# Two gated attention layers, gated linear attention and a convolutional feed-forward block

A Trainium2 kernel in Tile, and a series of changes to it. Each change is traced through the code, then its result is given.

The kernel runs 1024 tokens through two layers that join causal-free attention with a spatial gating branch, then through a gated linear attention stage and a feed-forward block with a three-tap convolution. The large weights arrive as [128, 1024] chunks through `Weights`, which loads them in list order and splits each into a high and a low F32R part, so that three matmuls per contraction step stand for one fp32 product. `Norms` normalises token blocks and turns them on the TensorEngine into the two `hT` halves, kept in the tags `X0` and `X1`, which the attention stage also reuses for `XA` and `XB`. SBUF pools are opened as two stacks, left and right, and every tile waits for the release of the tile that held its bytes. The TensorEngine runs in program order under `manual_schedule`, as do the Vector and Scalar engines in the closing loop; all other ordering comes from tracked dependencies and slot releases.

## The inputs

The reference program's inputs, by name, type and shape:

~~~text
x: float32 [1, 1024, 1024]
w_in: float32 [2, 1024, 2816]
w_out: float32 [2, 1024, 1024]
pre_g: float32 [2, 1024]
post_g: float32 [2, 1024]
ln_a_g: float32 [2, 512]
ln_a_b: float32 [2, 512]
spatial_w: float32 [2, 8, 128, 128]
spatial_b: float32 [2, 8, 128]
q_norm_g: float32 [2, 64]
k_norm_g: float32 [2, 64]
l0_norm1_2: float32 [1024]
l0_gla_w_in_2: float32 [1024, 3088]
l0_gla_w_alpha_up_2: float32 [16, 512]
l0_gla_b_alpha_2: float32 [512]
l0_gla_out_norm_2: float32 [1024]
l0_gla_w_out_2: float32 [1024, 1024]
l0_norm2_2: float32 [1024]
l0_ffn_w_up_2: float32 [1024, 5632]
l0_ffn_conv_w_2: float32 [3, 5632]
l0_ffn_conv_b_2: float32 [5632]
l0_ffn_w_down_2: float32 [2816, 1024]
l1_norm1_2: float32 [1024]
l1_rwkv_mu_2: float32 [6, 1024]
l1_rwkv_w_rkv_2: float32 [3, 1024, 1024]
l1_rwkv_w0_2: float32 [1024]
l1_rwkv_w1_2: float32 [1024, 64]
l1_rwkv_w2_2: float32 [64, 1024]
l1_rwkv_a0_2: float32 [1024]
l1_rwkv_a1_2: float32 [1024, 64]
l1_rwkv_a2_2: float32 [64, 1024]
l1_rwkv_g1_2: float32 [1024, 128]
l1_rwkv_g2_2: float32 [128, 1024]
l1_rwkv_k_k_2: float32 [1024]
l1_rwkv_k_a_2: float32 [1024]
l1_rwkv_r_k_2: float32 [1024]
l1_rwkv_gn_g_2: float32 [1024]
l1_rwkv_gn_b_2: float32 [1024]
l1_rwkv_w_out_2: float32 [1024, 1024]
l1_norm2_2: float32 [1024]
l1_ffn_w_up_2: float32 [1024, 5632]
l1_ffn_conv_w_2: float32 [3, 5632]
l1_ffn_conv_b_2: float32 [5632]
l1_ffn_w_down_2: float32 [2816, 1024]
l2_norm1_2: float32 [1024]
l2_sb_w_qkv_2: float32 [1024, 3072]
l2_sb_w_out_2: float32 [1024, 1024]
l2_norm2_2: float32 [1024]
l2_ffn_w_up_2: float32 [1024, 5632]
l2_ffn_conv_w_2: float32 [3, 5632]
l2_ffn_conv_b_2: float32 [5632]
l2_ffn_w_down_2: float32 [2816, 1024]
l3_norm1_2: float32 [1024]
l3_ml_w_in_2: float32 [1024, 3080]
l3_ml_b_if_2: float32 [8]
l3_ml_out_norm_2: float32 [1024]
l3_ml_w_out_2: float32 [1024, 1024]
l3_norm2_2: float32 [1024]
l3_ffn_w_up_2: float32 [1024, 5632]
l3_ffn_conv_w_2: float32 [3, 5632]
l3_ffn_conv_b_2: float32 [5632]
l3_ffn_w_down_2: float32 [2816, 1024]
final_norm_2: float32 [1024]
~~~

## The kernel

This version passes the check below.

~~~python
from contextlib import ExitStack
import numpy as np
import concourse.bass as bass
import concourse.tile as tile
from concourse import mybir
F32 = mybir.dt.float32
F32R = mybir.dt.float32r
U32 = mybir.dt.uint32
AF = mybir.ActivationFunctionType
ALU = mybir.AluOpType
AX = mybir.AxisListType
PSUM = bass.MemoryType.PSUM
DRAM = bass.MemoryType.DRAM
EPS = 1e-6
NT = 8
KT = 8
FT = 22
N_WARM = 20
def build(tc, a):
    nc = tc.nc
    seq = [0]
    def T(pool, shape, tag, dt=F32, bufs=None):
        seq[0] += 1
        return pool.tile(shape, dt, tag=tag, name=f"{tag}_{seq[0]}", bufs=bufs)
    def opened(stack, name, side="left"):
        return stack.enter_context(tc.tile_pool(name=name, bufs=1, side=side, reuse_waits="tile"))
    def opened_psum(stack, name):
        return stack.enter_context(tc.tile_pool(name=name, bufs=1, space=PSUM, reuse_waits="tile"))
    def tt(out, in0, in1, op, eng=None):
        (eng or nc.vector).tensor_tensor(out=out, in0=in0, in1=in1, op=op)
    def stt(out, in0, scalar, in1, op0, op1):
        nc.vector.scalar_tensor_tensor(out=out, in0=in0, scalar=scalar, in1=in1, op0=op0, op1=op1)
    def mm(out, lhsT, rhs, start, stop):
        nc.tensor.matmul(out, lhsT, rhs, start=start, stop=stop)
    def act(out, in_, func, **kw):
        nc.scalar.activation(out=out, in_=in_, func=func, **kw)
    def load(out, in_):
        nc.sync.dma_start(out=out, in_=in_)
    def split(hi, lo, src, on_act=False):
        if on_act:
            nc.scalar.copy(hi, src)
        else:
            nc.vector.tensor_copy(hi, src)
        tt(lo, src, hi, ALU.subtract)
    top = ExitStack()
    top.enter_context(tc.manual_schedule(engines={mybir.EngineType.PE}))
    cst = opened(top, "cst")
    dram = top.enter_context(tc.tile_pool(name="dram", bufs=1, space=DRAM))
    ident = T(cst, [128, 128], "ident")
    load(ident, a["cst"][:, 0:128])
    identr = T(cst, [128, 128], "identr", F32R)
    nc.vector.tensor_copy(identr, ident)
    nhalf = T(cst, [128, 8], "nhalf")
    nc.vector.memset(nhalf, -0.5)
    def rstd_of(ss, n=1):
        v = T(cst, [128, n], f"ve{n}", bufs=4)
        nc.vector.tensor_scalar(out=v, in0=ss, scalar1=EPS, scalar2=None, op0=ALU.add)
        r = T(cst, [128, n], f"rs{n}", bufs=4)
        tt(r, v, nhalf[:, 0:n], ALU.pow, nc.gpsimd)
        return r
    def bcast(p, src, n, tag, bufs=1):
        t = T(p, [128, n], tag, bufs=bufs)
        load(t, src.broadcast_to([128, n]))
        return t
    xpool = opened(top, "xpool")
    def big(i, dt=F32R):
        return T(xpool, [128, 8192], f"X{i}", dt)
    def hT_half(i):
        return big(i).rearrange("p (s k t) -> p s k t", s=2, k=KT)
    class Weights:
        def __init__(self, names, p, p5, n5):
            self.p, self.p5, self.n5 = p, p5, n5
            self.chunks = [a[m][i] for m in names for i in range(a[m].shape[0])]
            self.done = []
            self.at = 0
        def get(self, n=1, ahead=4, on_act=False):
            i, self.at = self.at, self.at + n
            self.fill(ahead, on_act)
            return self.done[i:i + n]
        def fill(self, ahead, on_act=False):
            while len(self.done) < min(self.at + ahead, len(self.chunks)):
                i = len(self.done)
                raw = T(self.p, [128, 1024], "raw", bufs=2)
                load(raw, self.chunks[i])
                if i < self.n5 and (i - self.n5) % 8 > 2:
                    w = T(self.p5, [128, 2, 1024], "w5", F32R, bufs=5)
                else:
                    w = T(self.p, [128, 2, 1024], "w", F32R, bufs=3)
                split(w[:, 0], w[:, 1], raw, on_act)
                self.done.append(w)
    def to_T(src, dst, c0, ps_pool, n, k0=0):
        for j in range(0, n, 4):
            ps = T(ps_pool, [128, 4, 128], "tr", bufs=2)
            for k in range(4):
                nc.tensor.transpose(ps[:, k], src[:, (j + k) * 128:(j + k + 1) * 128], ident)
            split(dst[:, 0, k0 + j:k0 + j + 4, c0:c0 + 128],
                  dst[:, 1, k0 + j:k0 + j + 4, c0:c0 + 128], ps, on_act=True)
    def norm_scale(xt, xn, g, junk=None):
        ss = T(cst, [128, 1], "ss", bufs=4)
        act(xn if junk is None else junk, xt, AF.Square, scale=1.0 / 32, accum_out=ss)
        r = rstd_of(ss)
        stt(xn, xt, r, g, ALU.mult, ALU.mult)
    def steps3(ps, L, R, ks, first, last):
        for k in ks:
            mm(ps, L(k, 0), R(k, 0), k == first, False)
            mm(ps, L(k, 0), R(k, 1), False, False)
            mm(ps, L(k, 1), R(k, 0), False, k == last)
    def mm3(ps, L, R, n):
        steps3(ps, L, R, range(n), 0, n - 1)
    def stat(hT, t):
        h, c = hT[t // 4], (t % 4) * 128
        return lambda k, s: h[:, s, k, c:c + 128]
    def wcols(ws, ncol):
        per = 1024 // ncol
        v = [w.rearrange("p s (k c) -> p s k c", c=ncol) for w in ws]
        return lambda k, s: v[k // per][:, s, k % per, :]
    def tok(src, t):
        return src[t * 128:(t + 1) * 128, :]
    class Norms:
        def __init__(self, src, g, tile=None, ps_pool=None, ahead=2):
            self.src, self.g, self.tile, self.ps, self.ahead = src, g, tile, ps_pool, ahead
            self.raw, self.ready, self.at, self.hT = [], [], 0, []
        def fetch(self, xt=None):
            xt = self.tile("xt") if xt is None else xt
            load(xt, tok(self.src, len(self.raw)))
            self.raw.append(xt)
        def start(self, xn=None, junk=None):
            t = len(self.ready)
            if t < NT:
                if t == len(self.raw):
                    self.fetch()
                xn = self.tile("xn") if xn is None else xn
                norm_scale(self.raw[t], xn, self.g, junk)
                self.ready.append(xn)
        def turn(self, j):
            if self.at % 4 == 0 and j == 0:
                self.hT.append(hT_half(self.at // 4))
            t = self.at
            to_T(self.ready[t][:, 512 * j:], self.hT[t // 4], (t % 4) * 128, self.ps, 4, 4 * j)
            self.at += j
        def next(self):
            if self.at == NT:
                return
            while len(self.ready) < min(NT, self.at + self.ahead):
                self.start()
            self.turn(0)
            self.turn(1)
            self.start()
    x_cur = a["x"]
    sW = ExitStack()
    pW = opened(top, "pW")
    W = Weights(["w_in0", "w_out0", "w_in1", "w_out1", "gla_w_in", "gla_w_out", "w_up", "w_down"],
                pW, opened(sW, "pW5"), 94)
    g_pre = T(cst, [128, 1024], "gpre")
    norms = Norms(x_cur, g_pre)
    for l in range(2):
        sP = ExitStack()
        psL = opened_psum(sP, f"psA{l}")
        def tr(dt=F32):
            return T(psL, [128, 4, 128], "tr", dt, bufs=2)
        x_new = T(dram, [1024, 1024], f"x{l}")
        q_d = T(dram, [1024, 512], f"q{l}")
        y_d = T(dram, [1024, 512], f"y{l}")
        gb_d = T(dram, [512, 1024], f"gb{l}")
        sE = ExitStack()
        pE = opened(sE, f"pE{l}", "right")
        vn = [T(pE, [128, NT, 512], f"vn{s}", F32R) for s in range(2)]
        sN = ExitStack()
        pN = opened(sN, f"pN{l}", "right")
        norms.tile, norms.ps = lambda tag: T(pN, [128, 1024], tag, bufs=2), psL
        if l == 0:
            norms.fetch()
            load(g_pre, a["pre_g"][0:1, :].broadcast_to([128, 1024]))
            warm = tr()
            for _ in range(N_WARM):
                mm(warm[:, 0], ident, ident, True, True)
            norms.start()
            ws = W.get(4, 0, True)
            norms.start()
            norms.next()
        else:
            ws = W.get(4)
        hT = norms.hT
        lng = bcast(pE, a["ln_a_g"][l:l + 1, :], 512, "lng")
        lnb = bcast(pE, a["ln_a_b"][l:l + 1, :], 512, "lnb")
        sb = T(pE, [128, 8], "sb")
        load(sb, a["sb"][l])
        def token_block(ws, ncol, use, after=None, mid=None):
            for t in range(NT):
                ps = T(psL, [128, 512], "mm", bufs=6)[:, 0:ncol]
                for ks in (range(0, 4), range(4, KT)):
                    steps3(ps, stat(hT, t), wcols(ws, ncol), ks, 0, KT - 1)
                    if mid is not None and ks[0] == 0:
                        mid(t)
                use(t, ps)
                if after is not None:
                    after(t)
        def use_v(t, ps):
            st = T(pE, [128, 6], "bn", bufs=2)
            nc.vector.bn_stats(out=st, in_=ps)
            mv = T(pE, [128, 2], "mv", bufs=2)
            nc.vector.bn_aggr(out=mv, in_=st)
            r = rstd_of(mv[:, 1:2])
            v1 = T(pE, [128, 512], "t1", bufs=4)
            stt(v1, ps, mv[:, 0:1], lng, ALU.subtract, ALU.mult)
            stt(v1, v1, r, lnb, ALU.mult, ALU.add)
            split(vn[0][:, t], vn[1][:, t], v1, on_act=True)
        token_block(ws, 512, use_v, lambda t: t >= l and norms.next(), lambda t: l == t == 0 and norms.next())
        sN.close()
        sY = ExitStack()
        pY = opened(sY, f"pY{l}", "right")
        yA = T(pY, [128, NT, 512], "yA")
        wsT = W.get()[0]
        def spatial(h):
            ps = T(psL, [128, 512], "mm", bufs=6)
            mm3(ps, lambda k, s: wsT[:, s, h * 128:h * 128 + 128],
                lambda k, s: vn[s][:, :, h * 64:h * 64 + 64], 1)
            act(yA[:, :, h * 64:h * 64 + 64], ps.rearrange("p (c d) -> p c d", d=64),
                AF.Identity, bias=sb[:, h:h + 1])
        late = []
        def use_g(t, ps):
            th = T(pE, [128, 512], "t1", bufs=4)
            act(th, ps, AF.Tanh, scale=0.5)
            stt(th, th, 1.0, ps, ALU.add, ALU.mult)
            late.append((t, th))
            if t >= 2:
                while late:
                    i, x = late.pop(0)
                    stt(yA[:, i], x, 0.5, yA[:, i], ALU.mult, ALU.mult)
        def after_g(t):
            if t == 1:
                for h in range(8):
                    spatial(h)
        token_block(W.get(4), 512, use_g, after_g)
        def use_u(t, ps):
            tt(yA[:, t], ps, yA[:, t], ALU.mult)
            load(tok(y_d, t), yA[:, t])
        token_block(W.get(4), 512, use_u)
        sY.close()
        sE.close()
        sR = ExitStack()
        pR = opened(sR, f"pR{l}")
        Kst = T(pR, [128, 2, 2, 1024], "K", F32R)
        V = T(pR, [128, NT, 2, 192], "V", F32R)
        sT_ = ExitStack()
        pT = opened(sT_, f"pT{l}", "right")
        cs = T(cst, [128, 1024], "gpost").rearrange("p (j t d) -> p j t d", j=2, t=NT)
        load(cs, a["rope"])
        tab = T(pT, [128, 2, 2, NT, 64], "tab")
        for i, nm, sc in ((1, "k_norm_g", 1.0), (0, "q_norm_g", 0.125)):
            g = bcast(pT, a[nm][l:l + 1, :], 64, "g64")
            gsw = T(pT, [128, 64], "gsw")
            gv, sv = (x.rearrange("p (b u i) -> p b u i", u=2, i=16) for x in (g, gsw))
            for u in range(2):
                nc.vector.tensor_copy(sv[:, :, u], gv[:, :, 1 - u])
            for j, x in enumerate((g, gsw)):
                stt(tab[:, i, j], cs[:, j], sc, x.unsqueeze(1).broadcast_to([128, NT, 64]), ALU.mult, ALU.mult)
        def rope(dst, ps, n, i, t):
            sq = T(pT, [128, n * 64], f"sq{n}", bufs=n // 4 or 1)
            act(sq, ps, AF.Square, scale=0.125)
            hv = lambda x: x.rearrange("p (h d) -> p h d", d=64)
            s = T(pT, [128, n], f"s{n}", bufs=2)
            nc.vector.tensor_reduce(out=s, in_=hv(sq), axis=AX.X, op=ALU.add)
            r = rstd_of(s, n)
            qn = T(pT, [128, n * 64], f"qn{n}", bufs=2)
            tt(hv(qn), hv(ps), r.unsqueeze(2).broadcast_to([128, n, 64]), ALU.mult)
            tt(hv(dst), hv(qn), tab[:, i, 0, t].unsqueeze(1).broadcast_to([128, n, 64]), ALU.mult)
            w4 = lambda x: x.rearrange("p (h b u i) -> p h b u i", b=2, u=2, i=16)
            st4 = tab[:, i, 1, t].rearrange("p (b u i) -> p b u i", u=2, i=16)
            for u in range(2):
                tt(w4(sq)[:, :, :, u, :], w4(qn)[:, :, :, 1 - u, :],
                   st4[:, :, u, :].unsqueeze(1).broadcast_to([128, n, 2, 16]), ALU.mult, nc.gpsimd)
            tt(dst, dst, sq, ALU.add)
        kds = {}
        def use_kv(t, ps):
            vv = ps[:, 128:256].rearrange("p (v d) -> p v d", d=64)
            nc.scalar.copy(V[:, t, :, 0:64], vv)
            tt(V[:, t, :, 64:128], vv, V[:, t, :, 0:64], ALU.subtract)
            nc.scalar.copy(V[:, t, :, 128:192], V[:, t, :, 0:64])
            kr = T(pT, [128, 128], "kr")
            rope(kr, ps[:, 0:128], 2, 1, t)
            kd = kds[t] = T(pT, [128, 2, 128], "kd", F32R, bufs=3)
            split(kd[:, 0], kd[:, 1], kr)
        def turn_k(t):
            kd = kds.pop(t)
            pk = tr(F32R)[:, 0:2]
            for s in range(2):
                nc.tensor.transpose(pk[:, s], kd[:, s], identr)
            for v in range(2):
                for e in range(2):
                    nc.scalar.copy(Kst[64 * e:64 * e + 64, :, v, t * 128:t * 128 + 128], pk[64 * v:64 * v + 64])
        token_block(W.get(2), 256, use_kv, lambda t: turn_k(t - 2) if t >= 2 else None)
        qTs, qss = {}, {}
        def use_q(t, ps):
            qr = T(pT, [128, 512], "t1", bufs=2)
            rope(qr, ps, 8, 0, t)
            if t == 0:
                qss[0] = T(pT, [128, 8, 2, 64], "qs", F32R)
                split_q(0, qr)
            else:
                load(tok(q_d, t), qr)
        def split_q(qt, q):
            split(qss[qt][:, :, 0], qss[qt][:, :, 1], q.rearrange("p (h d) -> p h d", d=64))
        def prep_turn(g):
            qt, kv = divmod(g, 2)
            qT = qTs[g] = T(pR, [128, 4, 128], "qT", F32R, bufs=2)
            pq = tr(F32R)
            for k in range(4):
                nc.tensor.transpose(pq[:, k], qss[qt][:, 4 * kv + k].rearrange("p s d -> p (s d)"), identr)
            nc.scalar.copy(qT, pq)
        token_block(W.get(4), 512, use_q, lambda t: kds and turn_k(min(kds)))
        ws = W.get(4)
        def gate_b(u, ps, th):
            hf, j = 1 - u // 4, u % 4
            for k in range(0, KT, 2):
                steps3(ps, wcols(ws[j:j + 1], 128), lambda k, s: hT[hf][:, s, k, :], range(k, k + 2), 0, KT - 1)
                if k < KT - 2:
                    yield
            act(th, ps, AF.Tanh, scale=0.5)
            stt(th, th, 1.0, ps, ALU.add, ALU.mult)
            load(gb_d[j * 128:(j + 1) * 128, hf * 512:hf * 512 + 512], th)
            yield
        for u in range(6):
            for _ in gate_b(u, T(psL, [128, 512], "mm", bufs=6), T(pT, [128, 512], "t1", bufs=2)):
                pass
            if u in (1, 2):
                prep_turn(u - 1)
        sT_.close()
        sP.close()
        sB = ExitStack()
        psL = opened_psum(sB, f"psB{l}")
        pB = opened(sB, f"pB{l}", "right")
        pQ = opened(sB, f"pQ{l}", "right")
        g_post = bcast(cst, a["post_g"][l:l + 1, :], 1024, "gpost")
        g_pre = bcast(cst, a["pre_g"][1:2, :] if l == 0 else a["norm1"], 1024, "gpre")
        XB = big(1, F32).rearrange("p (u k) -> p u k", u=8)
        qf, ya = XB[:, 7, 0:512], XB[:, 7, 512:1024]
        count = [0, 0]
        Ps, gbs, pos, yTs = {}, {}, {}, {}
        def prep_load(qt):
            gbs[qt] = T(pB, [128, 4, 128], "gb", bufs=2)
            for j in (0, 2):
                load(gbs[qt][:, j:j + 2], gb_d[128 * j:128 * j + 256, qt * 128:qt * 128 + 128]
                     .rearrange("(j p) t -> p j t", p=128))
            if qt:
                load(qf, tok(q_d, qt))
                qss[qt] = T(pQ, [128, 8, 2, 64], "qs", F32R)
                split_q(qt, qf)
        def scores(g):
            qt, kv = divmod(g, 2)
            sm = T(pQ, [128, 4], "sm", bufs=3)
            P = {}
            for hh in (0, 2, 1, 3):
                ps = T(psL, [128, 1024], "S", bufs=2)
                for c in range(2):
                    for s in range(2):
                        mm(ps[:, 512 * c:512 * c + 512], qTs[g][:, hh],
                           Kst[:, s, kv, 512 * c:512 * c + 512], s == 0, s == 1)
                    if c == 0:
                        yield
                nm = T(pQ, [128, 1], "nm", bufs=4)
                nc.vector.reduce_max(out=nm, in_=ps, axis=AX.X, negate=True)
                P[hh] = XB[:, count[1] % 7]
                count[1] += 1
                act(P[hh], ps, AF.Exp, bias=nm, accum_out=sm[:, hh:hh + 1])
                if hh == 3:
                    ri = T(pQ, [128, 4], "ri", bufs=3)
                    nc.vector.reciprocal(ri, sm)
                    rb = T(pQ, [128, 4, 64], "rb")
                    nc.vector.tensor_copy(rb, ri.unsqueeze(2).broadcast_to([128, 4, 64]))
                    Ps[g] = P, rb
                yield
        def turn(g, u):
            qt, kv = divmod(g, 2)
            P, rb = Ps[g]
            pr, k2 = divmod(u, 4)
            ptr = tr().rearrange("p (k e) t -> p k e t", k=2)
            for k in range(2):
                for e in range(2):
                    kt = 2 * k2 + k
                    nc.tensor.transpose(ptr[:, k, e], P[pr + 2 * e][:, kt * 128:kt * 128 + 128], ident)
            PT = XA[:, count[0] % 8]
            count[0] += 1
            split(PT[:, 0], PT[:, 1], ptr, on_act=True)
            return PT
        def gate(g):
            qt, kv = divmod(g, 2)
            rb = Ps[g][1]
            pr_ = tr()[:, 0:2]
            for j in range(2):
                nc.tensor.transpose(pr_[:, j], rb[:, 2 * j:2 * j + 2].rearrange("p h d -> p (h d)"), ident)
            gr = gbs[qt][:, 2 * kv:2 * kv + 2]
            stt(gr, gr, 0.5, pr_, ALU.mult, ALU.mult)
        def attend(g, u, PT):
            qt, kv = divmod(g, 2)
            pr, k2 = divmod(u, 4)
            if k2 == 0:
                pos[pr] = T(psL, [128, 512], "po", bufs=1)[:, 0:256]
            po = pos[pr]
            for k in range(2):
                kt = 2 * k2 + k
                for s in range(2):
                    mm(po, V[:, kt, kv, pr * 64:pr * 64 + 128], PT[:, s, k].rearrange("p h t -> p (h t)"),
                       kt == 0 and s == 0, kt == 7 and s == 1)
            if k2 == 3:
                mine, other = slice(64 * pr, 64 * pr + 64), slice(64 - 64 * pr, 128 - 64 * pr)
                ol = T(pB, [128, 256], "ol")
                nc.scalar.copy(ol[mine], po[other])
                tt(ol[mine], po[mine], ol[mine], ALU.add)
                gr = gbs[qt][mine, 2 * kv:2 * kv + 2]
                tt(gr, ol[mine].rearrange("p (j t) -> p j t", j=2), gr, ALU.mult)
                if kv == 1 and pr == 1:
                    yb = yTs[qt, 1] = T(pB, [128, 2, 4, 128], "yb", F32R)
                    split(yb[:, 0], yb[:, 1], gbs.pop(qt), on_act=True)
        def turn_ya(qt):
            load(ya, tok(y_d, qt))
            yTs[qt, 0] = T(pB, [128, 2, 4, 128], "ya", F32R)
            to_T(ya, yTs[qt, 0], 0, psL, 4)
        def project(qt):
            xt = T(pB, [128, 1024], "xt")
            load(xt, tok(x_cur, qt))
            tmp = T(pB, [128, 1024], "tmp")
            ss = T(cst, [128, 2], "ss2", bufs=2)
            for c in range(2):
                ps = T(psL, [128, 512], "o", bufs=1)
                for k in range(KT):
                    steps3(ps, lambda k, s: yTs[qt, k // 4][:, s, k % 4, :], wcols(wo[4 * c:4 * c + 4], 512),
                           [k], 0, KT - 1)
                    if k < KT - 1:
                        yield
                sl = slice(512 * c, 512 * c + 512)
                act(tmp[:, sl], ps, AF.Square, scale=1.0 / 32, accum_out=ss[:, c:c + 1])
                tt(tmp[:, sl], ps, g_post[:, sl], ALU.mult)
                if c == 1:
                    s = T(cst, [128, 1], "ss", bufs=4)
                    tt(s, ss[:, 0:1], ss[:, 1:2], ALU.add)
                    r = rstd_of(s)
                    stt(xt, tmp, r, xt, ALU.mult, ALU.add)
                    load(tok(x_new, qt), xt)
                yield
        wo = W.get(8, 0)
        units = [gate_b(6, T(psL, [128, 512], "o", bufs=1), T(pB, [128, 1024], "xt")[:, 0:512]),
                 gate_b(7, T(psL, [128, 512], "po", bufs=1), T(pB, [128, 1024], "tmp")[:, 0:512])]
        for i, _ in enumerate(scores(0)):
            next(units[i // 4])
        XA = big(0).rearrange("p (u s k h t) -> p u s k h t", u=8, s=2, k=2, h=2)
        prep_load(0)
        norms = Norms(x_new, g_pre, ps_pool=psL)
        lag, queue = [], []
        for g in range(2 * NT):
            qt, kv = divmod(g, 2)
            nxt = scores(g + 1) if g + 1 < 2 * NT else iter(())
            if kv == 0 and qt + 1 < NT:
                prep_load(qt + 1)
            if g == 2 * NT - 1:
                W.fill(4, True)
            for u in range(8):
                PT = turn(g, u)
                next(nxt, None)
                if u == 1:
                    gate(g)
                if u == 5 and g + 2 < 2 * NT:
                    prep_turn(g + 2)
                if kv == 0 and u == 2 and qt > 0:
                    queue.append(project(qt - 1))
                if queue and next(queue[0], 0) == 0:
                    queue.pop(0)
                    if queue:
                        next(queue[0])
                if kv == 1 and u == 7:
                    turn_ya(qt)
                lag.append((g, u, PT))
                if len(lag) > 2:
                    attend(*lag.pop(0))
                if g == 2 * NT - 1 and u in (1, 3, 5):
                    i = u // 2 + 1
                    norms.fetch(XB[:, i])
                    norms.start(XB[:, i], XB[:, 3 if i < 3 else 4])
        queue.append(project(NT - 1))
        while lag:
            attend(*lag.pop(0))
        for p in queue:
            for i in range(16):
                if p is queue[-1] and i % 2 == 0 and i < 12:
                    norms.turn(i // 2 % 2)
                next(p, None)
        sB.close()
        sR.close()
        x_cur = x_new
    x_new = T(dram, [1024, 1024], "xg")
    y_d = T(dram, [1024, 1024], "yg")
    sH = ExitStack()
    pY = opened(sH, "pY", "right")
    yTs = {0: [T(pY, [128, 2, 4, 128], f"yT{j}", F32R) for j in range(2)]}
    sG = ExitStack()
    pG = opened(sG, "pG", "right")
    pG4 = opened(sG, "pG4", "right")
    psG = opened_psum(sG, "psG")
    aT = T(pG, [33, 1024], "aT")
    nc.vector.memset(aT[32:33], 1.0)
    wup = T(pG, [33, 512], "wup")
    load(wup, a["w_alpha_up"])
    tri = T(pG, [128, 128], "tri")
    load(tri, a["cst"][:, 128:256])
    mask = T(pG, [128, 128], "mask")
    load(mask, a["cst"][:, 256:384])
    was = T(pG, [128, 1536], "kk", F32R)[:, 0:1024].rearrange("p (k c) -> p k c", k=8)
    def f4(dt=F32):
        return T(pG4, [128, NT, 128], "f4", dt, bufs=5)
    norms.tile, norms.ps = lambda tag: f4().rearrange("p t i -> p (t i)"), psG
    on = bcast(cst, a["gla_out_norm"], 1024, "gpost")
    def gmm(n=512):
        return T(psG, [128, 512], "mm", bufs=2)[:, 0:n]
    def split_alpha():
        wal = f4()
        load(wal, a["w_alpha_down"])
        nc.vector.tensor_copy(was, wal)
        tt(was[:, :, 16:32], wal[:, :, 16:32], was[:, :, 0:16], ALU.subtract)
    def alpha_low():
        for hf in range(2):
            ps = gmm()
            for k in range(KT):
                for s in range(2):
                    mm(ps, was[:, k], hT[hf][:, s, k, :], k == 0 and s == 0, k == KT - 1 and s == 1)
            nc.scalar.copy(aT[0:32, hf * 512:hf * 512 + 512], ps[0:32])
    def log_decay(h):
        z = T(psG, [128, NT, 128], "big")
        for t in range(NT):
            mm(z[:, t], aT[:, t * 128:t * 128 + 128], wup[:, h * 128:h * 128 + 128], True, True)
        la = f4()
        act(la, z, AF.Abs)
        act(la, la, AF.Exp, scale=-1.0)
        act(la, la, AF.Ln, bias=1.0)
        stt(la, z, 0.0, la, ALU.min, ALU.subtract)
        return la
    ch = lambda x: x.rearrange("p t (c i) -> p t c i", c=2)
    def decays(la):
        bT = T(psG, [128, NT, 128], "big")
        for i in range(NT):
            mm(bT[:, i], la[:, i], tri, True, True)
        eb, enb, ek = f4(), f4(), f4()
        act(enb, bT, AF.Exp, scale=-1.0)
        bl = T(pG, [128, NT, 2, 1], "bl")
        nc.vector.tensor_copy(bl, ch(bT)[:, :, :, 63:64])
        tt(ch(ek), bl.broadcast_to([128, NT, 2, 64]), ch(bT), ALU.subtract)
        act(ek, ek, AF.Exp)
        act(eb, bT, AF.Exp)
        eA = T(pG, [128, NT, 1], "eA")
        eB = T(pG, [128, NT, 1], "eB")
        eAB = T(pG, [128, NT, 1], "eAB")
        nc.vector.tensor_copy(eA, eb[:, :, 63:64])
        nc.vector.tensor_copy(eB, eb[:, :, 127:128])
        tt(eAB, eA, eB, ALU.mult)
        return eb, enb, ek, eA, eB, eAB
    def chunks(h, v, rs, kT, sT, q128, eAB):
        S = None
        for t in range(NT):
            if t < NT - 1:
                pk = T(psG, [128, 512], "tr", bufs=2)[:, 0:256]
                mm(pk, kT[:, t], v[t], True, True)
            po = T(psG, [128, 512], "po", bufs=2)[:, 0:256]
            mm(po, sT[:, t], v[t], True, S is None)
            if S is not None:
                mm(po, q128[:, t], S, False, True)
            if t < NT - 1:
                Sn = T(pG, [128, 256], "S", bufs=2)
                if S is None:
                    nc.scalar.copy(Sn, pk)
                else:
                    stt(Sn, S, eAB[:, t], pk, ALU.mult, ALU.add)
                S = Sn
            ss = T(cst, [128, 1], "ss", bufs=4)
            y = T(pG, [128, 256], "y", bufs=2)
            act(y, po, AF.Square, scale=1.0 / 16, accum_out=ss)
            r = rstd_of(ss)
            stt(y, po, r, on[:, h * 256:h * 256 + 256], ALU.mult, ALU.mult)
            stt(y, y, 0.5, rs[t], ALU.mult, ALU.mult)
            load(y_d[t * 128:t * 128 + 128, h * 256:h * 256 + 256], y)
            yield
    ws = W.get(2, 6)
    split_alpha()
    hT = norms.hT
    for h in range(4):
        if h:
            ws = W.get(2, 6)
            la = log_decay(h)
        v = []
        for t in range(NT):
            if h == 0 and t == 6:
                alpha_low()
                la = log_decay(0)
            ps = gmm(256)
            mm3(ps, stat(hT, t), wcols(ws, 256), KT)
            v.append(T(pG, [128, 256], "v", bufs=8))
            nc.scalar.copy(v[t], ps)
            if h == 0 and t:
                norms.next()
            elif h and t == 3:
                dec = decays(la)
        if h == 0:
            dec = decays(la)
        eb, enb, ek, eA, eB, eAB = dec
        kk = T(pG, [128, 1536], "kk").rearrange("p (t c i) -> p t c i", t=NT, c=3)
        ke = f4()
        ws = W.get(1, 6)
        for hf in range(2):
            ps = gmm().rearrange("p (t i) -> p t i", t=4)
            mm3(ps.rearrange("p t i -> p (t i)"), wcols(ws, 128), lambda k, s: hT[hf][:, s, k, :], KT)
            ts_ = slice(4 * hf, 4 * hf + 4)
            tt(kk[:, ts_, 0:3:2], ch(ps), ch(enb[:, ts_]), ALU.mult)
            tt(kk[:, ts_, 1], ps[:, :, 0:64], ek[:, ts_, 0:64], ALU.mult)
            tt(ke[:, ts_, 64:128], ps[:, :, 64:128], ek[:, ts_, 64:128], ALU.mult)
            tt(ke[:, ts_, 0:64], kk[:, ts_, 1], eB[:, ts_].broadcast_to([128, 4, 64]), ALU.mult)
        q128 = T(cst, [128, 1024], "gpre").rearrange("p (t i) -> p t i", t=NT)
        qB = T(pG, [128, NT, 64], "qB")
        kT = f4()
        ws = W.get(1, 6)
        for hf in range(2):
            ps = gmm().rearrange("p (t i) -> p t i", t=4)
            mm3(ps.rearrange("p t i -> p (t i)"), wcols(ws, 128), lambda k, s: hT[hf][:, s, k, :], KT)
            ts_ = slice(4 * hf, 4 * hf + 4)
            stt(q128[:, ts_, 0:64], ps[:, :, 0:64], 128.0 ** -0.5, eb[:, ts_, 0:64], ALU.mult, ALU.mult)
            stt(qB[:, ts_], ps[:, :, 64:128], 128.0 ** -0.5, eb[:, ts_, 64:128], ALU.mult, ALU.mult)
            tt(q128[:, ts_, 64:128], qB[:, ts_], eA[:, ts_].broadcast_to([128, 4, 64]), ALU.mult)
            pt = T(psG, [128, 4, 128], "tr", bufs=2)
            for k in range(4):
                nc.tensor.transpose(pt[:, k], ke[:, 4 * hf + k], ident)
            nc.scalar.copy(kT[:, 4 * hf:4 * hf + 4], pt)
        rs = []
        sT = f4()
        nc.gpsimd.memset(sT, 0.0)
        run = chunks(h, v, rs, kT, sT, q128, eAB)
        ws = W.get(2, 6)
        for t in range(NT):
            ps = gmm(256)
            for half in range(2):
                steps3(ps, stat(hT, t), wcols(ws, 256), range(4 * half, 4 * half + 4), 0, KT - 1)
                if half == 0 and t >= 6:
                    next(run)
            r_ = T(pG, [128, 256], "rs", bufs=3)
            rs.append(r_)
            act(r_, ps, AF.Tanh, scale=0.5)
            stt(r_, r_, 1.0, ps, ALU.add, ALU.mult)
            if t == 0:
                sc = T(psG, [128, NT, 128], "big")
                for i in range(NT):
                    mm(sc[:, i, 0:64], kk[:, i, 0:2].rearrange("p c i -> p (c i)"), q128[:, i, 0:64], True, True)
                    mm(sc[:, i, 64:128], kk[:, i, 1:3].rearrange("p c i -> p (c i)"), qB[:, i], True, True)
                nc.vector.copy_predicated(sT, mask.bitcast(U32).unsqueeze(1).broadcast_to([128, NT, 128]), sc)
            elif t > 1:
                next(run)
            if h == 3 and t == 4:
                y0 = f4().rearrange("p t i -> p (t i)")
                load(y0, tok(y_d, 0))
            elif h == 3 and t > 5:
                to_T(y0[:, 512 * (t - 6):], yTs[0][t - 6], 0, psG, 4)
    sG.close()
    pH = opened(sH, "pH", "right")
    psH = opened_psum(sH, "psH")
    g_pre = bcast(cst, a["norm2"], 1024, "gpre")
    hT = [hT_half(0), hT_half(1)]
    wo = W.get(8, 0)
    def turn_y(t):
        y = yrs.pop(t)
        yTs[t] = [T(pH, [128, 2, 4, 128], f"yT{j}", F32R, bufs=2) for j in range(2)]
        for j in range(2):
            to_T(y[:, 512 * j:], yTs[t][j], 0, psH, 4)
            yield
    def turn_x(t):
        xn = T(pH, [128, 1024], "xn", bufs=3)
        norm_scale(xts.pop(t), xn, g_pre)
        for j in (0, 4):
            to_T(xn[:, 128 * j:], hT[t // 4], (t % 4) * 128, psH, 4, j)
            yield
    xts, yrs = {}, {}
    for t in range(NT):
        for i in range(max(t, 1), min(t + 2, NT - 1) + 1):
            if i not in yTs and i not in yrs:
                yrs[i] = T(pH, [128, 1024], "yr", bufs=2)
                nc.scalar.dma_start(out=yrs[i], in_=tok(y_d, i))
        ty = turn_y(t + 1) if t + 1 < NT else iter(())
        tx = turn_x(t - 1) if t else iter(())
        xt = xts[t] = T(pH, [128, 1024], "xt", bufs=3)
        load(xt, tok(x_cur, t))
        for c in range(2):
            ps = T(psH, [128, 512], "mm", bufs=4)
            for half in range(2):
                steps3(ps, lambda k, s: yTs[t][k // 4][:, s, k % 4, :], wcols(wo[4 * c:4 * c + 4], 512),
                       range(4 * half, 4 * half + 4), 0, KT - 1)
                for step in ((), (tx,), (ty, tx), (ty,))[2 * c + half]:
                    next(step, None)
            sl = slice(512 * c, 512 * c + 512)
            tt(xt[:, sl], xt[:, sl], ps, ALU.add)
            if t == NT - 1 and c == 0:
                W.fill(3)
        load(tok(x_new, t), xt)
    xn = T(cst, [128, 1024], "gpost")
    norm_scale(xts[NT - 1], xn, g_pre)
    sH.close()
    sW.close()
    x_cur = x_new
    sF = ExitStack()
    pF = opened(sF, "pF", "right")
    gs = T(pF, [128, FT, 1024], "gs")
    cw = T(pF, [128, 2 * FT, 3], "cw")
    load(cw, a["conv_w"])
    cb = T(pF, [128, 2 * FT], "cb")
    load(cb, a["conv_b"])
    sU = ExitStack()
    pU = opened(sU, "pU", "right")
    psU = opened_psum(sU, "psU")
    cv = {}
    def up_mm(ps, w, hf):
        mm3(ps[:, 512 * hf:512 * hf + 512], w, lambda k, s: hT[hf][:, s, k, :], KT)
    def up_use(n, ps):
        i, g = divmod(n, 2)
        j = i + FT * g
        c = cv[g] = T(pU, [128, 1024], f"c{g}")
        act(c, ps, AF.Identity, scale=cw[:, j, 2:3], bias=cb[:, j:j + 1])
        stt(c[:, 1:], ps[:, :1023], cw[:, j, 1:2], c[:, 1:], ALU.mult, ALU.add)
        stt(c[:, 2:], ps[:, :1022], cw[:, j, 0:1], c[:, 2:], ALU.mult, ALU.add)
        if g == 1:
            th = T(pU, [128, 1024], "th")
            act(th, cv[0], AF.Tanh, scale=0.5)
            stt(th, th, 1.0, cv[0], ALU.add, ALU.mult)
            stt(gs[:, i], th, 0.5, cv[1], ALU.mult, ALU.mult)
    def gsplit(n):
        gT = gX[:, n % 4]
        split(gT[:, 0], gT[:, 1], gs[:, n % FT])
        return gT
    first = [(wcols(W.get(1, 2), 128), T(psU, [128, 1024], "u", bufs=3)) for _ in range(3)]
    for hf in range(2):
        for n, (w, ps) in enumerate(first):
            up_mm(ps, w, hf)
            if hf == 0 and n == 1:
                to_T(xn, hT[1], 384, psU, KT)
            if hf == 1:
                up_use(n, ps)
    for n in range(3, 2 * FT):
        w = wcols(W.get(1, 2), 128)
        ps = T(psU, [128, 1024], "u", bufs=3)
        up_mm(ps, w, 0)
        if n == 2 * FT - 1:
            gX = big(0).rearrange("p (u s k) -> p u s k", u=4, s=2)
            gTs = [gsplit(k) for k in range(2)]
        up_mm(ps, w, 1)
        up_use(n, ps)
    sU.close()
    sD = ExitStack()
    pD = opened(sD, "pD", "right")
    psD = opened_psum(sD, "psD")
    acc = big(1, F32).rearrange("p (t c) -> p t c", t=NT)
    load(acc, x_cur.rearrange("(t p) c -> p t c", p=128))
    gf = bcast(cst, a["final_norm"], 1024, "gpre")
    n = 0
    last = 4
    ssd = T(pD, [128, 2, NT], "ssd")
    def finish(t):
        ss = T(cst, [128, 1], "ss", bufs=4)
        tt(ss, ssd[:, 0, t:t + 1], ssd[:, 1, t:t + 1], ALU.add)
        r = rstd_of(ss)
        stt(acc[:, t], acc[:, t], r, gf, ALU.mult, ALU.mult)
        load(tok(a["out"], t), acc[:, t])
    for c in range(2):
        ps = [T(psD, [128, 512], "d", bufs=8) for t in range(NT)]
        gT, ww = {}, {}
        def down(t, ks):
            steps3(ps[t], lambda k, s: gT[k][:, s, t * 128:t * 128 + 128], lambda k, s: ww[k][:, s], ks, 0, FT - 1)
        for kt in range(0, FT, 2):
            w = W.get(1, 2, True)[0].rearrange("p s (k c) -> p s k c", k=2)
            for k in range(2):
                ww[kt + k] = w[:, :, k]
                gT[kt + k] = gTs.pop(0) if gTs else gsplit(n)
                n += 1
            if c == 0 or kt < FT - last:
                for t in (6, 7, 4, 5, 0, 1, 2, 3):
                    down(t, range(kt, kt + 2))
        if c == 1:
            tail = ExitStack()
            tail.enter_context(tc.manual_schedule(engines={mybir.EngineType.DVE, mybir.EngineType.Activation}))
        for t in range(NT):
            if c == 1:
                down(t, range(FT - last, FT))
            sl = acc[:, t, 512 * c:512 * c + 512]
            tt(sl, sl, ps[t], ALU.add)
            act(T(pD, [128, 512], "sq", bufs=2), sl, AF.Square, scale=1.0 / 32, accum_out=ssd[:, c, t:t + 1])
            if c == 1 and t:
                finish(t - 1)
    finish(NT - 1)
    tail.close()
    sD.close()
    sF.close()
    top.close()
def _rope_tables():
    inv = np.float32(10000.0) ** (-np.arange(0, 32, 2, dtype=np.float32) / np.float32(32))
    s = np.arange(1024)
    row, col = (s // 64).astype(np.float32), (s % 64).astype(np.float32)
    ar, ac = row[:, None] * inv[None, :], col[:, None] * inv[None, :]
    cos = np.concatenate([np.cos(ar), np.cos(ar), np.cos(ac), np.cos(ac)], 1)
    sin = np.concatenate([-np.sin(ar), np.sin(ar), -np.sin(ac), np.sin(ac)], 1)
    t = np.stack([cos, sin]).astype(np.float32).reshape(2, 8, 128, 64)
    return np.ascontiguousarray(t.transpose(2, 0, 1, 3))
def _constants():
    i = np.arange(128)
    same = (i[:, None] // 64) == (i[None, :] // 64)
    le = i[:, None] <= i[None, :]
    return np.concatenate([np.eye(128), (same & le) / 16.0, le], 1).astype(np.float32)
def _cols(w, n):
    k, c = w.shape[0] // 128, w.shape[1] // n
    per = 1024 // n
    return w.reshape(k // per, per, 128, c, n).transpose(3, 0, 2, 1, 4).reshape(c * (k // per), 128, 1024)
def pack(inputs):
    f = {k: np.asarray(v) for k, v in inputs.items()
         if not k.startswith(("l1_", "l2_", "l3_"))}
    d = {"x": f["x"][0], "cst": _constants(), "rope": _rope_tables()}
    for n in ("pre_g", "post_g", "ln_a_g", "ln_a_b", "q_norm_g", "k_norm_g"):
        d[n] = f[n]
    d["sb"] = f["spatial_b"].transpose(0, 2, 1)
    for l in range(2):
        w = f["w_in"][l]
        u, v, g, q, k, vv, gb = np.split(w, [512, 1024, 1536, 2048, 2176, 2304], axis=1)
        ws = f["spatial_w"][l].transpose(2, 0, 1).reshape(1, 128, 1024)
        d[f"w_in{l}"] = np.concatenate([_cols(v, 512), ws, _cols(g, 512), _cols(u, 512),
                                        _cols(w[:, 2048:2304], 256), _cols(q, 512), _cols(gb, 128)])
        d[f"w_out{l}"] = _cols(f["w_out"][l], 512)
    w = f["l0_gla_w_in_2"]
    parts = []
    for h in range(4):
        parts += [_cols(w[:, 1024 + 256 * h:1280 + 256 * h], 256), _cols(w[:, 512 + 128 * h:640 + 128 * h], 128),
                  _cols(w[:, 128 * h:128 * h + 128], 128), _cols(w[:, 2048 + 256 * h:2304 + 256 * h], 256)]
    d["gla_w_in"] = np.concatenate(parts)
    down = w[:, 3072:3088].reshape(8, 128, 16).transpose(1, 0, 2)
    d["w_alpha_down"] = np.concatenate([down, down, np.zeros((128, 8, 96), np.float32)], 2)
    up = f["l0_gla_w_alpha_up_2"]
    d["w_alpha_up"] = np.concatenate([up, up, f["l0_gla_b_alpha_2"][None]])
    d["gla_out_norm"] = f["l0_gla_out_norm_2"][None]
    d["gla_w_out"] = _cols(f["l0_gla_w_out_2"], 512)
    d["norm1"], d["norm2"] = f["l0_norm1_2"][None], f["l0_norm2_2"][None]
    up = f["l0_ffn_w_up_2"]
    c = _cols(up, 128)
    d["w_up"] = np.stack([c[:FT], c[FT:]], 1).reshape(2 * FT, 128, 1024)
    d["conv_w"] = f["l0_ffn_conv_w_2"].reshape(3, 2 * FT, 128).transpose(2, 1, 0)
    d["conv_b"] = f["l0_ffn_conv_b_2"].reshape(2 * FT, 128).transpose(1, 0)
    d["w_down"] = _cols(f["l0_ffn_w_down_2"], 512)
    d["final_norm"] = f["final_norm_2"][None]
    return {k: np.ascontiguousarray(v) for k, v in d.items()}
def kernel(**inputs):
    import concourse.bacc as _bacc
    from concourse.bass_utils import run_bass_kernel_spmd as _run
    nc = _bacc.Bacc("TRN2", target_bir_lowering=False, num_devices=1)
    arrays = pack(inputs)
    aps = {k: nc.dram_tensor(k, v.shape, mybir.dt.from_np(v.dtype), kind="ExternalInput").ap()
           for k, v in arrays.items()}
    aps["out"] = nc.dram_tensor("out", (1024, 1024), F32, kind="ExternalOutput").ap()
    with tile.TileContext(nc) as tc:
        build(tc, aps)
    r = _run(nc, [arrays], core_ids=[0])
    return r.results[0]["out"][None]
~~~

## The check

Each version is built for the chip and then run in the instruction-level simulator with its race detector on. The run must end, and the outputs must be finite and agree with the reference within bounds. A version can fail by a data race (a PSUM bank conflict among them), a semaphore race, a deadlock, NaN or inf, wrong values, a read of memory that it has not written, or a refusal by the build. The simulator fills memory that was never written with NaN and refuses most reads of bytes that still belong to an earlier tile. Tile gives a tile its slot at its first write; tiles of one tag take their slots in the order in which the code first writes them, while other ready work may be reordered; a deadlock over slots is found when the kernel is built.

## Change 1, to the kernel above

~~~diff
--- before.py
+++ after.py
@@ -820,8 +820,8 @@
         w = f["w_in"][l]
         u, v, g, q, k, vv, gb = np.split(w, [512, 1024, 1536, 2048, 2176, 2304], axis=1)
         ws = f["spatial_w"][l].transpose(2, 0, 1).reshape(1, 128, 1024)
-        d[f"w_in{l}"] = np.concatenate([_cols(v, 512), ws, _cols(g, 512), _cols(u, 512),
-                                        _cols(w[:, 2048:2304], 256), _cols(q, 512), _cols(gb, 128)])
+        d[f"w_in{l}"] = np.concatenate([_cols(v, 512), ws, _cols(g, 512), _cols(u, 512), _cols(q, 512),
+                                        _cols(w[:, 2048:2304], 256), _cols(gb, 128)])
         d[f"w_out{l}"] = _cols(f["w_out"][l], 512)
     w = f["l0_gla_w_in_2"]
     parts = []
~~~

In `pack`, the four `q` chunks of `w_in{l}` are moved ahead of the two chunks cut from `w[:, 2048:2304]`, while `build` is left as printed. Two things are to be checked: whether the two chunks that `W.get(2)` hands to the `use_kv` block hold the key and value columns in 256-column layout, and whether the `W.get(4)` of the `use_q` block returns the four `q` chunks.

`Weights` flattens `a[m][i]` in array order, and `get(n)` returns the next `n`. For layer 0 the array now holds v at 0–3, `ws` at 4, g at 5–8, u at 9–12, q at 13–16, key and value at 17–18 and gb at 19–22. `build` has taken 4 + 1 + 4 + 4 = 13 chunks when it calls `W.get(2)`, so `use_kv` receives 13 and 14, two q chunks. Each holds two 128-row slices of 512 columns, but `wcols(ws, 256)` reads it as four slices of 256. Step k = 1 thus multiplies `hT` slice 1 by row slice 0, columns 256–511, of q. Neither `Kst` nor `V` gets its columns.

The next `W.get(4)` returns 15–18: q row slices 4–7, used as steps 0–3, then the two key and value chunks read in 512-column layout.

Every chunk is [128, 1024] and the total stays 23, so shapes, slots and waits all fit and gb starts at 19. Attention simply runs on wrong queries, keys and values, and `project` carries that into `x_new`.

Verdict: it gives wrong values.

Result: the version gave wrong values.

~~~text
output 0 (1, 1024, 1024): relative error 1.292e+00 (under 2e-2 is asked for); farthest at (0, 2, 645): -11.746343612670898 for 7.537820339202881
~~~

## Change 2, to the kernel above

~~~diff
--- before.py
+++ after.py
@@ -507,7 +507,9 @@
     was = T(pG, [128, 1536], "kk", F32R)[:, 0:1024].rearrange("p (k c) -> p k c", k=8)
     def f4(dt=F32):
         return T(pG4, [128, NT, 128], "f4", dt, bufs=5)
-    norms.tile, norms.ps = lambda tag: f4().rearrange("p t i -> p (t i)"), psG
+    norms = Norms(x_cur, g_pre, lambda tag: f4().rearrange("p t i -> p (t i)"), psG)
+    norms.start()
+    norms.start()
     on = bcast(cst, a["gla_out_norm"], 1024, "gpost")
     def gmm(n=512):
         return T(psG, [128, 512], "mm", bufs=2)[:, 0:n]
@@ -579,6 +581,8 @@
             yield
     ws = W.get(2, 6)
     split_alpha()
+    norms.next()
+    norms.next()
     hT = norms.hT
     for h in range(4):
         if h:
@@ -593,9 +597,9 @@
             mm3(ps, stat(hT, t), wcols(ws, 256), KT)
             v.append(T(pG, [128, 256], "v", bufs=8))
             nc.scalar.copy(v[t], ps)
-            if h == 0 and t:
+            if h == 0:
                 norms.next()
-            elif h and t == 3:
+            elif t == 3:
                 dec = decays(la)
         if h == 0:
             dec = decays(la)
~~~

The GLA stage builds a new `Norms` over `x_cur` in place of the one carried from the attention tail, turning two tokens before the first head's loop. Two things are to be checked: whether `norms.hT` holds every token of `x_cur` before `stat` and `alpha_low` read it, and whether the five `f4` slots serve `xt`, `xn` and `wal` in write order without a circular wait.

After the layer loop `x_cur` is layer 1's `x_new` and `g_pre` is the tile loaded from `a["norm1"]`. Two `norms.next()` calls turn tokens 0 and 1, and each t of head 0 turns one more, so min(8, t + 2) tokens are turned when `stat(hT, t)` is read. Token 4, turned after t = 2, appends `hT_half(1)` to the very list that `hT` names. Token 7 is turned after t = 5, and `alpha_low` runs at t = 6. The attention tail's three tokens sit in an earlier `X0` tile that no matmul reads. Every token is in place before its reader.

The `f4` write order is xt0, xn0, xt1, xn1, `wal`: five tiles, five slots. An xt ends with the `stt` of `norm_scale`, an xn with its token's transposes, and `wal` with the subtraction into `was`. `next()` turns token i − 2 before it starts token i, so xt, xn, the previous xn and possibly `wal` are live, four at most. Each slot wait points to earlier code, and no circle forms.

Verdict: it passes the check.

Result: the version passed the check.

## Change 3, to the kernel above

~~~diff
--- before.py
+++ after.py
@@ -167,7 +167,7 @@
         vn = [T(pE, [128, NT, 512], f"vn{s}", F32R) for s in range(2)]
         sN = ExitStack()
         pN = opened(sN, f"pN{l}", "right")
-        norms.tile, norms.ps = lambda tag: T(pN, [128, 1024], tag, bufs=2), psL
+        norms = Norms(x_cur, g_pre, lambda tag: T(pN, [128, 1024], tag, bufs=2), psL)
         if l == 0:
             norms.fetch()
             load(g_pre, a["pre_g"][0:1, :].broadcast_to([128, 1024]))
@@ -177,9 +177,9 @@
             norms.start()
             ws = W.get(4, 0, True)
             norms.start()
-            norms.next()
         else:
             ws = W.get(4)
+        norms.next()
         hT = norms.hT
         lng = bcast(pE, a["ln_a_g"][l:l + 1, :], 512, "lng")
         lnb = bcast(pE, a["ln_a_b"][l:l + 1, :], 512, "lnb")
@@ -205,7 +205,7 @@
             stt(v1, ps, mv[:, 0:1], lng, ALU.subtract, ALU.mult)
             stt(v1, v1, r, lnb, ALU.mult, ALU.add)
             split(vn[0][:, t], vn[1][:, t], v1, on_act=True)
-        token_block(ws, 512, use_v, lambda t: t >= l and norms.next(), lambda t: l == t == 0 and norms.next())
+        token_block(ws, 512, use_v, lambda t: norms.next(), lambda t: t == 0 and norms.next())
         sN.close()
         sY = ExitStack()
         pY = opened(sY, f"pY{l}", "right")
~~~

Each layer now builds its own `Norms` over `x_cur`, and layer 1 follows the `norms.next()` schedule of layer 0 instead of continuing from tokens turned earlier. Two things are to be checked: whether in layer 1 each token is turned into `hT` before `stat(hT, t)` reads it, and whether the earlier `X0` and `X1` tiles are released before the new `hT_half` tiles are first written.

In layer 1 `x_cur` is layer 0's `x_new`, and `g_pre` holds `a["pre_g"][1:2, :]`. The first `norms.next()` finds nothing ready, starts tokens 0 and 1, turns token 0 and starts token 2. In the block, `mid` turns token 1 between the two halves of t = 0, and `after` turns one token per t. One token is turned before t = 0 and t + 2 before each later t, up to eight; token 4 follows t = 2 and token 7 follows t = 5, before `sN.close()`. Two slots each for xt and xn suffice, since token i − 2 is turned before token i is started. The transposes inside t = 0 use a `tr` bank, so by the Trainium skill's page "PSUM — Partial Sum Buffer" they cannot clear bits of the open `mm` bank.

Layer 0's tail made six `norms.turn` calls: three tokens from `XB` into an `X0` tile. The last `XB` reads are those transposes, and the last `X0` access is their split. Both stand earlier in the code, so the new `X0` and `X1` tiles wait only on earlier work.

Verdict: it passes the check.

Result: the version passed the check.

## Change 4, to the kernel above

~~~diff
--- before.py
+++ after.py
@@ -223,12 +223,12 @@
             act(th, ps, AF.Tanh, scale=0.5)
             stt(th, th, 1.0, ps, ALU.add, ALU.mult)
             late.append((t, th))
-            if t >= 2:
+            if t >= 1:
                 while late:
                     i, x = late.pop(0)
                     stt(yA[:, i], x, 0.5, yA[:, i], ALU.mult, ALU.mult)
         def after_g(t):
-            if t == 1:
+            if t == 0:
                 for h in range(8):
                     spatial(h)
         token_block(W.get(4), 512, use_g, after_g)
@@ -239,7 +239,7 @@
         sY.close()
         sE.close()
         sR = ExitStack()
-        pR = opened(sR, f"pR{l}")
+        pR = opened(sR, f"pR{l}", "right")
         Kst = T(pR, [128, 2, 2, 1024], "K", F32R)
         V = T(pR, [128, NT, 2, 192], "V", F32R)
         sT_ = ExitStack()
~~~

The `spatial` calls move from after token 1 to after token 0 of the `use_g` block, `late` drains from `t >= 1`, and `pR` opens on the right side. Two things are to be checked: whether `yA` holds all eight heads' `spatial` output before `use_g` first multiplies into it, and whether `pR` nests with `pE`, `pT`, `pB` and `pQ` so that `K` and `V` overlap no live tile.

`use_g(0, ps)` only appends to `late`, since t = 0 fails `t >= 1`. `after_g(0)` then issues `spatial` for h = 0 to 7. Each writes `yA[:, :, h * 64:h * 64 + 64]` for all eight token blocks, so the eight calls cover the whole 512 columns. Their inputs, both `vn` tiles, were filled by the eight `use_v` calls of the block before, and `wsT` was fetched before the g chunks. At t = 1 `late` holds tokens 0 and 1, and the first `stt` into `yA` follows all eight writes in the code; the dependency on `yA` orders it. Two of the four `t1` slots are held at once, and each of the six `mm` slots is freed by its own reader.

`sY.close()` and `sE.close()` empty the right stack before `pR` opens there. `pT` opens and closes above it, then `pB` and `pQ` do, and `sR.close()` is last. The bytes that `K` and `V` take belonged to tiles of the closed right-side pools, such as `vn`, whose last `spatial` reads come earlier and are waited for. Nothing live is overlapped.

Verdict: it passes the check.

Result: the version passed the check.
